# A change to a kernel

A Trainium2 kernel in raw Bass. Each change is traced through the code before it is run; then its result is given, and at the end why.

## The inputs

From the reference program:

~~~python
D_MODEL = 1024
BATCH = 1
SEQ = 1024
DEPTH = 1
DEC_BATCH = 8
DEC_SEQ = 1
PAST_LEN = 8192
PAGE_SIZE = 128
CONV_W = D_MODEL // 2
CONV_K = 3
GLA_HEADS = 4
GLA_V = D_MODEL // 2
GLA_K = GLA_V // 2
GLA_DK = GLA_K // GLA_HEADS
GLA_DV = GLA_V // GLA_HEADS
GLA_RANK = 16
GLA_TAU = 16.0
GLA_CHUNK = 64
MIX_W = CONV_W + GLA_V
IN_COLS = 3 * CONV_W + 2 * GLA_K + 2 * GLA_V + GLA_RANK
IN_SPLITS = (CONV_W, 2 * CONV_W, 3 * CONV_W, 3 * CONV_W + GLA_K, 3 * CONV_W + 2 * GLA_K,
             3 * CONV_W + 2 * GLA_K + GLA_V, 3 * CONV_W + 2 * GLA_K + 2 * GLA_V)
N_MEM = 256
MEM_HEADS = 4
MEM_DH = D_MODEL // MEM_HEADS
N_GROUPS = 4
EXP_PER_GROUP = 4
N_EXPERTS = N_GROUPS * EXP_PER_GROUP
TOP_K_INNER = 2
EXPERT_FF = 256
EPS = 1e-6
kernel_name = "hymba_conv_gla_hiermoe_step"
~~~

The reference program's inputs, by name, type and shape:

~~~text
x_prompt: float32 [1, 1024, 1024]
x_sample: float32 [8, 1, 1024]
state_conv: float32 [1, 8, 2, 512]
state_gla: float32 [1, 8, 4, 64, 128]
cache_mem_k: float32 [1, 8, 256, 4, 256]
cache_mem_v: float32 [1, 8, 256, 4, 256]
mem_prompt: float32 [1, 256, 1024]
norm_mix: float32 [1, 1024]
w_in: float32 [1, 1024, 3088]
conv_w: float32 [1, 3, 512]
gla_gate_up: float32 [1, 16, 256]
gla_gate_b: float32 [1, 256]
gla_out_norm: float32 [1, 512]
w_out: float32 [1, 1024, 1024]
norm_mem: float32 [1, 1024]
w_q: float32 [1, 1024, 1024]
w_k: float32 [1, 1024, 1024]
w_v: float32 [1, 1024, 1024]
w_o: float32 [1, 1024, 1024]
norm_ffn: float32 [1, 1024]
router_group: float32 [1, 1024, 4]
router_group_b: float32 [1, 4]
router_expert: float32 [1, 4, 1024, 4]
router_expert_b: float32 [1, 4, 4]
w_gate: float32 [1, 16, 1024, 256]
w_up: float32 [1, 16, 1024, 256]
w_down: float32 [1, 16, 256, 1024]
norm_final: float32 [1024]
~~~

## The kernel

This version passes the check below. Parts that the changes do not touch are left out, as marked.

~~~python
import math
from contextlib import ExitStack
import concourse.bass as bass
from concourse import mybir
F32 = mybir.dt.float32
F32R = mybir.dt.float32r
BF16 = mybir.dt.bfloat16
I32 = mybir.dt.int32
U32 = mybir.dt.uint32
ALU = mybir.AluOpType
ACT = mybir.ActivationFunctionType
AX = mybir.AxisListType
P = 128
def build(nc, x_prompt, x_sample, state_conv, state_gla, cache_mem_k, cache_mem_v, mem_prompt,
# ... lines 15 to 18 left out
    D = x_prompt.shape[2]
    KB = D // P
    SEQ = x_prompt.shape[1]
    DB = x_sample.shape[0]
    NT = SEQ // P
    TILES = NT + 1
    COLS = SEQ + DB
# ... lines 26 to 29 left out
    HEADS, DK, DV = 4, 64, 128
    QB = HEADS * DK // P
    VB = HEADS * DV // P
# ... lines 33 to 37 left out
    NG, EG = 4, 4
    NE = NG * EG
    FF = w_gate.shape[3]
    EPS = 1e-6
    EXTRA = P // NG
    CAP = P + EXTRA - DB
# ... lines 44 to 51 stand in the diff
    assert COLS < TOKB
    WR = 6
# ... lines 54 to 59 left out
    def add(kind, i, w, c0, n=P):
# ... lines 61 to 110 left out
    order = [("mem", t) for t in range(MB)]
# ... lines 112 to 159 left out
    def token_stage(stage):
        HALF = KB // 2
        seq = [("tok", (stage, 0, 0, HALF)), ("tok", (stage, 1, 0, HALF)),
# ... lines 163 to 167 left out
        for t in range(2, NT if stage == 2 else 0):
# ... lines 169 to 177 left out
            if t == NT - 1:
                seq.append(("places", 0))
            seq += [("tok", (stage, t, KB - 2, KB)), ("rsum", t - 1), ("norm", stage * TILES + t)]
            if t == SPLIT_T:
# ... lines 182 to 189 stand in the diff
    order += token_stage(1)
    order.insert(order.index(("norm", TILES + 1)), ("split", at[("mq", 0)]))
# ... lines 192 to 208 left out
        one, two = t + 1 < NT, t + 2 < NT
# ... lines 210 to 218 left out
    own = token_stage(2)
# ... lines 220 to 226 left out
    with ctx:
        def sb(name, shape, dt=F32):
            return ctx.enter_context(nc.sbuf_tensor(name, shape, dt))
# ... lines 230 to 238 left out
        d_x2 = dram("d_x2", [COLS, D])
# ... lines 240 to 248 left out
        base, tot = {}, 0
# ... lines 250 to 252 left out
        arena_at = nc.sbuf_base
# ... lines 254 to 266 left out
        def region(k, off=0, n=None, parts=P):
            n = sizes[k] - off if n is None else n
            assert off + n <= sizes[k], (k, off, n)
            return arena[0:parts, base[k] + off:base[k] + off + n]
        ident = sb("ident", [P, P])
        ones = sb("ones", [P, P])
        tri = sb("tri", [P, P], F32R)
        ones_r = sb("ones_r", [P, P], F32R)
# ... lines 275 to 310 left out
        vtm = region("vtm").rearrange("p (t n) -> p t n", t=TILES)
# ... lines 312 to 315 left out
        S = region("S").rearrange("p (s k v) -> p s k v", s=4, k=QB)
        gain = region("qe", 0, D)
        TW = COLS + 2
        tmp = [region("tmp", i * TW, TW) for i in range(4)]
# ... lines 320 to 324 left out
        lrT = region("qk", 3 * COLS, COLS, STACK)
        tri_f = region("qk", 2 * KB * D + W_OFF - 2 * D - base["qk"], P)
# ... lines 327 to 333 stand in the diff
        mv_sb = region("vtm", KB * MEM, MB * D).rearrange("p (m d) -> p m d", m=MB)
        kprod = region("vtm", KB * MEM + MB * D, DH)
        pTz = region("vtm", KB * MEM + MB * D, MB * DB * DB * MH).rearrange("p (m b e) -> p m b e", m=MB, b=DB)
# ... lines 337 to 342 left out
        on = region("tmp", 3 * TW, HEADS * DV).rearrange("p (q k v) -> p q k v", q=2, k=QB)
# ... lines 344 to 349 left out
        G = [pb("G0", [P, 3, 512]), pb("G1", [P, 3, 512])]
        T = pb("T", [P, 2, 512])
        OUT = [G[0][:, 1:3, :], G[1][:, 1:3, :]]
        lower4 = T[:, :, 0:QB * P].rearrange("p q (k n) -> p q k n", k=QB)
        back = G[1][:, 1:3, :]
# ... lines 355 to 403 left out
        links = {}
        def chain(eng, sm):
            count = [0]
            def link(ins):
                count[0] += 1
                ins.then_inc(sm, 1)
                eng.wait_ge(sm, count[0])
# ... lines 411 to 460 left out
        hT = [place(base["zb"] + i * D, D).rearrange("p (k n) -> p k n", k=KB) for i in range(2)]
# ... lines 462 to 467 left out
        fgain = place(base["qe"] + 3 * D, D)
        xg = [place(tot - (2 - i) * D, D) for i in range(2)]
# ... lines 470 to 480 left out
        tabr = nc.alloc_sbuf_tensor_at("tabr", [P, 4 * KB * P], F32R, offset=act_at + 4 * 2 * KB * COLS)
        taken = [0]
        def take(n, of=tabs):
            taken[0] += n
            assert taken[0] <= 4 * KB * P
            return of[:, taken[0] - n:taken[0]]
        def t3(ap, a):
            return ap.rearrange("p (a b) -> p a b", a=a)
        PARTS = ((0, SPLIT_T), (SPLIT_T, NT), (NT, TILES))
        OH = [take(2 * (b - a) * NE).rearrange("p (c t e) -> p c t e", c=2, e=NE) for a, b in PARTS]
        M = t3(take(TILES * NE, tabr), TILES)
        Mp = t3(take(TILES * NE, tabr), TILES)
        sel = t3(take(TILES * NE), TILES)
        eq = t3(take(TILES * NE), TILES)
        NA, NB, NC = 2 * SPLIT_T, 2 * (NT - SPLIT_T), 2 * (TILES - NT)
        pr_ = take(3 * NA * NE)
        run = t3(pr_[:, 0:TILES * NE], TILES)
# ... lines 498 to 509 stand in the diff
        work = nc.alloc_sbuf_tensor_at("work", [P, SEQ // 2], F32, offset=smask_at)
        used = [0]
        def vec(name, *shape):
            n = math.prod(shape)
            used[0] += n
            assert used[0] <= SEQ // 2, name
            flat = work[:, used[0] - n:used[0]]
            return flat if len(shape) == 1 else (t3(flat, shape[0]) if len(shape) == 2 else
                                                 flat.rearrange("p (a b c) -> p a b c", a=shape[0], b=shape[1]))
# ... lines 519 to 525 left out
        kst = const("kst", 3, NE)
        dph = const("dph", NE)
        fld = vec("fld", 3, 2, TILES)
# ... lines 529 to 535 stand in the diff
        assert 3 * COLUMNS <= P
        tci = sb("tci", [P, NE], I32)
        stepi = sb("stepi", [P, COLUMNS], I32)
        posi = sb("posi", [P, P], I32)
        toki = sb("toki", [P, TILES], I32)
        tidx = sb("tidx", [P, COLUMNS], I32)
        accx = sb("accx", [P, COLUMNS], I32)
        outx = sb("outx", [P, COLUMNS], I32)
        outs = sb("outs", [P, COLUMNS], I32)
        tab_oid = sb("tab_oid", [P, OVER], I32)
        tab_nov = sb("tab_nov", [P, 1], I32)
# ... lines 547 to 555 stand in the diff
        HTp = G[0][:, 1, 0:FF].rearrange("p (k n) -> p k n", k=FF // P)
        Y = G[1][:, 1:3, :]
# ... lines 558 to 573 left out
            sp.dma_start(caches[V_IN[b]], cache_mem_v[0, b].rearrange("(m p) h d -> p m (h d)", p=P)).then_inc(vc_in[V_IN[b]], 16)
        def all_out(eng, n):
# ... lines 576 to 596 stand in the diff
            for p in range(WR, NE):
                sp.wait_ge(s["moe_done"], last_step(p - WR) + 1)
                load_expert(sp, p)
            extra = overflow_count(sp)
            with sp.If(extra > 0):
                for c in range(OVER):
                    with sp.If(extra > c):
                        x = bass.ds(sp.value_load(tab_oid[0:1, c:c + 1], min_val=0, max_val=NE - 1), 1)
                        gu, dn = weights(0)
                        sp.wait_ge(s["moe_done"], MAIN + c)
                        sp.dma_start(gu[:, 0], w_gate[0, x].rearrange("o (p k) f -> p (o k) f", p=P)).then_inc(wt_in[0], 16)
                        sp.dma_start(gu[:, 1], w_up[0, x].rearrange("o (p k) f -> p (o k) f", p=P)).then_inc(wt_in[0], 16)
                        sp.dma_start(dn, w_down[0, x].rearrange("o (p k) d -> p (o k) d", p=P)).then_inc(wt_in[0], 16)
            all_out(sp, MAIN)
        def pool_moe(pool):
            pool.wait_ge(s["l_ids"], 1)
# ... lines 613 to 615 left out
            pool.wait_ge(s["xg_z"], 1)
            def reach(st):
# ... lines 618 to 624 stand in the diff
                                        bounds_check=n - 1, oob_is_err=False).then_inc(s[f"xg_in{st % 2}"], 16)
            def gather_x(st):
                if st == 0:
                    pool.wait_ge(s["xg_z"], 2)
                if st >= 2:
                    pool.wait_ge(s["y_rdy"], st - 1)
                if st >= 3:
                    pool.wait_ge(s[f"acc_out{(st - 3) % 2}"], 16 * ((st - 3) // 2 + 1))
                n = reach(st)
                pool.indirect_dma_start(out=xr[st % 2], out_offset=None, in_=d_x2[0:n, :],
                                        in_offset=bass.IndirectOffsetOnAxis(ap=tidx[:, st:st + 1].bitcast(U32), axis=0),
                                        bounds_check=n - 1, oob_is_err=False).then_inc(s[f"xr_in{st % 2}"], 16)
            def scatter_acc(st):
                pool.wait_ge(s["y_rdy"], st + 1)
                pool.indirect_dma_start(out=d_x2, out_offset=bass.IndirectOffsetOnAxis(ap=accx[:, st:st + 1].bitcast(U32), axis=0),
                                        in_=acc[st % 2], in_offset=None, bounds_check=COLS - 1,
                                        oob_is_err=False).then_inc(s[f"acc_out{st % 2}"], 16)
            def scatter_out(st):
                pool.wait_ge(s["fin_rdy"], st - NG)
# ... lines 644 to 648 left out
                                        oob_is_err=False).then_inc(s[f"y_out{st % 2}"], 16)
            gather_h(0)
# ... lines 651 to 661 stand in the diff
                if st + 4 < MAIN:
                    gather_h(st + 4)
                scatter_acc(st)
# ... lines 665 to 679 left out
        def pe_rank(pe, h):
            t0, t1 = PARTS[h]
# ... lines 682 to 691 stand in the diff
            pe.wait_ge(s["r_pt"], h + 1)
            if h == 0:
                pe.wait_ge(s["res_done"], TILES + NT)
            for t in range(t0, t1):
                for c in range(2):
# ... lines 697 to 702 stand in the diff
                for i in range(2 * TILES):
                    c, t = divmod(i, TILES)
                    ins = pe.matmul(FLD, at_pos[0:rows[t], c, t, :], stF[0:rows[t], i, :], start=(i == 0), stop=(i == 2 * TILES - 1))
                ins.then_inc(s["l_F"], 1)
# ... lines 707 to 721 stand in the diff
                    for q, p in enumerate(ps):
                        r = slice(q * EXTRA, (q + 1) * EXTRA)
# ... lines 724 to 749 left out
                    pe.wait_ge(wt_in[slot_of(p)], 48 * (p // WR + 1))
            transpose_rows(0)
# ... lines 752 to 758 stand in the diff
                weights_here(st)
                gate_up(st, experts_of(st))
# ... lines 761 to 768 left out
            with pe.If(extra > 0):
                for c in range(OVER):
                    with pe.If(extra > c):
                        transpose_rows(MAIN + c)
                        pe.wait_ge(wt_in[0], 48 * (SLOT0_LOADS + c + 1))
                        gate_up(MAIN + c, [0])
                        hid_transpose(MAIN + c)
# ... lines 776 to 783 stand in the diff
            def hidden(st):
                act.wait_ge(s["ht_done"], st + 1)
                act.copy(hidT[st % 2], HTp).then_inc(s["hidT_rdy"], 1)
            def squares(st):
                act.wait_ge(s["y_rdy"], st + 1)
                if st - 2 > NG:
                    act.wait_ge(s[f"y_out{st % 2}"], 32 * len([t for t in range(st % 2, st, 2) if t > NG]))
                act.activation(fin[st % 2], acc[st % 2], ACT.Square, accum_out=cst[:, st, 0:1]).then_inc(s["c_sq"], 1)
                act.wait_ge(s["c_sq"], st - NG)
# ... lines 793 to 814 left out
        def bc(ap, shape):
            return ap.to_broadcast(shape)
# ... lines 817 to 848 left out
        def dve_choose(dve, h):
            link = links["dve"]
            v = nc.vector
            t0, t1 = PARTS[h]
            n = t1 - t0
            dve.wait_ge(s["r_L"], t1)
# ... lines 855 to 869 left out
            for c in range(2):
                first_of(sl, mx[:, c, t0:t1], eq[:, t0:t1, :], run[:, t0:t1, :], mask16[:, t0 * NE:t1 * NE], OH[h][:, c])
                if c == 0:
# ... lines 873 to 879 stand in the diff
                    elif t > t0:
# ... lines 881 to 889 stand in the diff
                link(v.reduce_sum(fld[:, f, :, t0:t1], prodK[h][:, f].rearrange("p (c t) e -> p c t e", c=2), AX.X))
        def dve_places(dve, h):
            link = links["dve"]
            v = nc.vector
            t0, t1 = PARTS[h]
# ... lines 895 to 915 stand in the diff
            link(v.tensor_single_scalar(p_, p_, P - 1, ALU.bitwise_and))
            link(v.scalar_tensor_tensor(c_, r, float(P), dc, ALU.is_ge, ALU.mult))
# ... lines 918 to 939 stand in the diff
            link(v.tensor_tensor_scan(oend, bc(stepf[:, 1:2], [P, NE]), tcf, 0.0, ALU.mult, ALU.add))
            link(v.tensor_tensor(obase, oend, tcf, ALU.subtract))
# ... lines 942 to 945 left out
        def dve_moe(dve):
            link = links["dve"]
            v = nc.vector
            def product(st):
                dve.wait_ge(s["sg_done"], st + 1)
                if st >= 2:
# ... lines 952 to 958 stand in the diff
            link(v.reciprocal(wsel[:, 0, :], wt1))
# ... lines 960 to 963 left out
            link(v.tensor_single_scalar(pos, pos, 7, ALU.logical_shift_right))
            link(v.scalar_tensor_tensor(tq, pos, float(MAIN), obv, ALU.add, ALU.add))
# ... lines 966 to 972 stand in the diff
                wait_x_out(dve, t)
            n = 2 * TILES
            def each(ap, m):
                return bc(ap.rearrange("p c t -> p (c t)").unsqueeze(2), [P, n, m])
# ... lines 977 to 988 stand in the diff
            link(v.scalar_tensor_tensor(outx[:, :], later, -float(PAD), tidx[:, :], ALU.mult, ALU.add))
# ... lines 990 to 996 stand in the diff
            link(v.reduce_sum(tq.rearrange("p c t -> p (c t)")[:, 0:OVER], cmp_, AX.X))
            link(v.tensor_copy(tab_oid[:, :], tq.rearrange("p c t -> p (c t)")[:, 0:OVER]))
            v.tensor_copy(tab_nov[:, :], oend[:, NE - 1:NE]).then_inc(s["l_tab"], 1)
            def combine(st):
# ... lines 1001 to 1004 left out
                dve.wait_ge(s[f"xr_in{b}"], 16 * (st // 2 + 1))
                if st >= 2:
                    dve.wait_ge(s[f"acc_out{b}"], 16 * (st // 2))
                v.scalar_tensor_tensor(acc[b].rearrange("p (a n) -> p a n", a=2), Y, wslot[:, st:st + 1],
                                       xr[b].rearrange("p (a n) -> p a n", a=2), ALU.mult, ALU.add).then_inc(s["y_rdy"], 1)
            def normed(st):
                b = st % 2
                if st == NG + 1:
                    dve.wait_ge(s["gain_in"], 16 * 4)
                dve.wait_ge(s["c_rt"], st - NG)
                link(v.reciprocal(cst[:, st, 0:1], cst[:, st, 2:3]))
                v.scalar_tensor_tensor(fin[b], acc[b], cst[:, st, 0:1], fgain, ALU.mult, ALU.mult).then_inc(s["fin_rdy"], 1)
# ... lines 1017 to 1032 left out
        def _(sp):
# ... lines 1034 to 1083 left out
            sp.dma_start(gain, norm_mix[0].partition_broadcast(P)).then_inc(s["gain_in"], 16)
# ... lines 1085 to 1089 left out
            for what, i in order:
# ... lines 1091 to 1099 left out
                elif what == "norm":
                    j, stage, t = nseq[i], i // TILES, i % TILES
                    if stage == 1:
                        sp.wait_ge(s["res_done"], t + 1)
                        sp.dma_start(drows(d_x1, t), xb[j % 2][0:rows[t], :]).then_inc(x_out[j % 2], 16)
# ... lines 1105 to 1116 stand in the diff
                    sp.wait_ge(s["mem_dve"], K_DVE)
                    sp.wait_ge(s["mem_act"], K_ACT)
# ... lines 1119 to 1121 left out
                elif what == "memout":
# ... lines 1123 to 1131 left out
                    sp.dma_start(d_mkT, region("vtm", MB * D, KB * MEM)).then_inc(s["mk_spill"], 16)
# ... lines 1133 to 1146 left out
                elif what == "ysplit":
                    sp.wait_ge(s["gs_o"], 1)
                    sp.wait_ge(s["gs_out"], 16 * 2 * QB)
                    sp.dma_start(gain, norm_mem[0].partition_broadcast(P)).then_inc(s["gain_in"], 16)
# ... lines 1151 to 1153 left out
                elif what == "caches":
# ... lines 1155 to 1157 left out
                    sp.dma_start(region("vtm", 0, KB * MEM), d_mkT).then_inc(s["mkv_in"], 16)
# ... lines 1159 to 1164 left out
                    sp.wait_ge(s["tok_done"], TILES)
# ... lines 1166 to 1170 left out
                elif what == "qh":
# ... lines 1172 to 1178 left out
                    sp.dma_start(qb[i % 2], d_q[i].partition_broadcast(P)).then_inc(s["q_io"], 16)
# ... lines 1180 to 1193 left out
                elif what == "gain3":
                    sp.wait_ge(s["q_o"], DB)
                    sp.dma_start(gain, norm_ffn[0].partition_broadcast(P)).then_inc(s["gain_in"], 16)
# ... lines 1197 to 1208 left out
        def _(pool):
# ... lines 1210 to 1215 left out
            pool.iota(toki[:, :], pattern=[[P, TILES]], base=0, channel_multiplier=1).then_inc(s["iota_rdy"], 1)
# ... lines 1217 to 1229 left out
        def _(pe):
# ... lines 1231 to 1282 left out
            def token_rows(stage, t, k0, k1):
                r, c0 = rows[t], t * P
                kind = ("out", "o")[stage - 1]
                if k0 == 0:
                    if stage == 2 and t == NT:
                        pe.wait_ge(s["r_pt"], 1)
                    if t >= 2:
                        pe.wait_ge(s["res_done"], (stage - 1) * TILES + t - 1)
                    elif stage == 1:
                        wait_third(pe, at[("g", VB - 1)], NCH - 1)
# ... lines 1293 to 1367 left out
            def router_sum(t):
# ... lines 1369 to 1371 left out
                pe.matmul(G[1][0:rows[t], 0, 0:20], rT[:, t % 2, 0:rows[t]], rsel[:, :], start=True, stop=True).then_inc(s["r_sum"], 1)
# ... lines 1373 to 1380 left out
            for what, i in order:
# ... lines 1382 to 1528 left out
                elif what == "gsb":
                    if i == 0:
                        pe.wait_ge(s["gs_a"], 1)
                        pe.wait_ge(s["st_ev"], 2)
# ... lines 1533 to 1539 stand in the diff
                    for k in range(QB):
                        for b in range(DB):
# ... lines 1542 to 1619 left out
        def _(act):
            link = chain(act, s["a_ch"])
            def split_hi(n):
                width = blocks[n][2]
                act.wait_ge(raw_in[raw_slot(n)], 16 * raw_loads(n))
                if mem_row[n]:
# ... lines 1626 to 1629 left out
                    act.copy(MEM_W[n % 4][0], raw_rows(n)).then_inc(s["hi_done"], 1)
                    return
                if v_rows[n]:
# ... lines 1633 to 1636 left out
                    act.copy(v_half(kinds[n][1], 0), raw_rows(n).rearrange("p (k n) -> p k n", k=2)).then_inc(s["hi_done"], 1)
# ... lines 1638 to 1646 left out
                act.copy(w_hi[:, nth[n] % 2, :, 0:width], raw[:, raw_slot(n), :, 0:width]).then_inc(s["hi_done"], 1)
            def split_rows_hi(n):
# ... lines 1649 to 1660 left out
                act.copy(wt[:, w_rows(kind, k), :], raw_rows(n)).then_inc(s["hi_done"], 1)
# ... lines 1662 to 1682 left out
            def third_out(n, c):
# ... lines 1684 to 1686 left out
                if kind == "cc":
# ... lines 1688 to 1692 left out
                    act.copy(tmp[1][:, 2 + c * CH:2 + (c + 1) * CH], gla_at[:, c, 0:CH]).then_inc(s["tf_a"], 1)
# ... lines 1694 to 1699 left out
                act.activation(tmp[1][:, third(c)], gla_at[:, c, 0:CH], ACT.Silu).then_inc(s["tf_a"], 1)
            def evac_fwd(f, t, col0, r):
                act.wait_ge(s["fwd_done"], f + 1)
                dst = mem_hi[f] if f < MB else act_hi[:, :, col0:col0 + r]
                act.copy(dst, fwd_at(f).rearrange("p a (k n) -> p (a k) n", n=P)[:, :, 0:r]).then_inc(s["nhi_done"], 1)
# ... lines 1705 to 1719 left out
            def late(i):
                j, stage, t = nseq[i], i // TILES, i % TILES
                f, r = MB + j, rows[t]
                if stage == 2:
# ... lines 1724 to 1726 left out
                    act.copy(h3T[j % 2][:, :, 0:r], fwd_at(f).rearrange("p a (k n) -> p (a k) n", n=P)[:, :, 0:r]).then_inc(s["nlo_done"], 1)
                else:
                    if stage == 1:
                        act.wait_ge(s["tok_done"], t + 1)
# ... lines 1731 to 1934 left out
        def _(dve):
            link = links["dve"] = chain(dve, s["d_ch"])
            v = nc.vector
            def split_lo(n):
# ... lines 1939 to 1948 left out
                if kinds[n][0] == "lr":
                    v.tensor_tensor(w_hi[:, nth[n] % 2, :, width:STACK], raw[:, raw_slot(n), :, 0:width], w_hi[:, nth[n] % 2, :, 0:width],
                                    ALU.subtract).then_inc(s["split_done"], 1)
                    return
                v.tensor_tensor(w_lo[:, nth[n] % 2, :, 0:width], raw[:, raw_slot(n), :, 0:width], w_hi[:, nth[n] % 2, :, 0:width],
                                ALU.subtract).then_inc(s["split_done"], 1)
            def split_rows_lo(n):
                j = w_rows(*kinds[n])
                dve.wait_ge(s["hi_done"], n + 1)
                v.tensor_tensor(wt[:, j + 1, :], raw_rows(n), wt[:, j, :], ALU.subtract).then_inc(s["split_done"], 1)
# ... lines 1959 to 1981 left out
            def conv(b):
                uu, y = tmp[1], feat[:, VB + b, :]
                wait_third(dve, at[("ch", b)], NCH - 1)
                if b == 0:
                    dve.wait_ge(s["const_in"], N_CONST)
                    v.tensor_tensor(rw[:, :, 0:20], rw[:, :, 0:20], bcast(gff[:, :].unsqueeze(2), [P, KB, 20]), ALU.mult).then_inc(s["rw_rdy"], 1)
# ... lines 1988 to 1998 left out
            def evac_lo(f, col0, r):
# ... lines 2000 to 2002 left out
                v.tensor_tensor(lo, fwd_at(f).rearrange("p a (k n) -> p (a k) n", n=P)[:, :, 0:r], hi, ALU.subtract).then_inc(s["nlo_done"], 1)
# ... lines 2004 to 2007 left out
            def residual(i):
# ... lines 2009 to 2012 left out
                dve.wait_ge(s["tok_done"], (stage - 1) * TILES + t + 1)
# ... lines 2014 to 2018 left out
            def norm_step(i):
# ... lines 2020 to 2028 left out
                if p == 0:
                    dve.wait_ge(s["gain_in"], 16 * (stage + 1))
# ... lines 2031 to 2038 left out
            def bcast(ap, shape):
                return ap.to_broadcast(shape)
# ... lines 2041 to 2043 left out
            for what, i in order:
# ... lines 2045 to 2076 left out
                elif what == "gate":
                    dve.wait_ge(s["masks_rdy"], 1)
                    for b in range(QB):
                        u = use_z(b)
                        dve.wait_ge(free[grp[u]], cnt[u] + 1)
                        v.scalar_tensor_tensor(tmp[b][:, 0:COLS], zT[:, b, :], -1.0, zT[:, b, :], ALU.mult, ALU.max).then_inc(s["z_abs"], 1)
# ... lines 2083 to 2086 left out
                elif what == "prep":
# ... lines 2088 to 2095 left out
                    v.tensor_tensor(c3(tmp[3]), bcast(z3[:, :, CHUNK - 1:CHUNK], [P, NCK, CHUNK]), z3, ALU.subtract).then_inc(s["p_d"], 1)
                    v.tensor_tensor(c3(tmp[1]), z3, bcast(z3[:, :, CHUNK // 2:CHUNK // 2 + 1], [P, NCK, CHUNK]), ALU.subtract).then_inc(s["p_d"], 1)
                    dve.wait_ge(s["p_e"], 4 * b + 1)
                    v.tensor_tensor(qe[:, b, :], qT[:, b, 0:SEQ], tmp[0][:, 0:SEQ], ALU.mult).then_inc(s["p_m"], 1)
# ... lines 2100 to 2103 left out
                    v.tensor_tensor(zT[:, b, 0:SEQ], kT[:, b, 0:SEQ], tmp[3][:, 0:SEQ], ALU.mult).then_inc(s["p_m"], 1)
                    dve.wait_ge(s["p_e"], 4 * b + 3)
                    dve.wait_ge(s["p_m"], 4 * b + 1)
                    v.tensor_tensor(qT[:, b, 0:SEQ], qT[:, b, 0:SEQ], tmp[2][:, 0:SEQ], ALU.mult).then_inc(s["p_m"], 1)
                    dve.wait_ge(s["p_e"], 4 * b + 4)
                    dve.wait_ge(s["p_m"], 4 * b + 2)
                    v.tensor_tensor(kT[:, b, 0:SEQ], kT[:, b, 0:SEQ], tmp[1][:, 0:SEQ], ALU.mult).then_inc(s["p_m"], 1)
# ... lines 2111 to 2134 left out
                elif what == "go":
# ... lines 2136 to 2139 left out
                        dve.wait_ge(s["a_gt"], t)
                    v.tensor_tensor(on, heads_out, bcast(gst[:, 2 * HEADS:3 * HEADS].rearrange("p (q k) -> p q k", q=2).unsqueeze(3),
# ... lines 2142 to 2148 stand in the diff
                        for half in range(2):
                            r = slice(half * DK, (half + 1) * DK)
# ... lines 2151 to 2176 left out
                elif what == "yg":
                    dve.wait_ge(s["g_used"], NCH * VB)
# ... lines 2179 to 2184 left out
                elif what == "ys":
                    for p, (a, b, f) in enumerate(((0, CB, VB), (CB, KB - 1, 0), (KB - 1, KB, VB - 1))):
                        dve.wait_ge(s["ys_hi"], 3 * i + p + 1)
                        v.tensor_tensor(act_lo[:, a:b, third(i)], feat[:, f:f + b - a, third(i)], act_hi[:, a:b, third(i)],
                                        ALU.subtract).then_inc(s["ys_lo"], 1)
# ... lines 2190 to 2223 left out
                elif what == "pvk":
                    p, h = divmod(i, UP)
                    dve.wait_ge(s["s_pvhi"], i + 1)
                    v.tensor_tensor(act_lo[:, 2 * h:2 * h + 2, p * PT:(p + 1) * PT], pv_at[i % 2], act_hi[:, 2 * h:2 * h + 2, p * PT:(p + 1) * PT],
                                    ALU.subtract).then_inc(s["s_pvlo"], 1)
                elif what == "sout" and i == 1:
# ... lines 2230 to 2235 left out
                    dve.wait_ge(s["tok_done"], TILES)
# ... lines 2237 to 2239 left out
                elif what == "xgz":
                    v.memset(xr[1], 0.0)
                    link(v.memset(xg[0], 0.0))
                    v.memset(xg[1], 0.0).then_inc(s["xg_z"], 1)
# ... lines 2244 to 2280 left out
~~~

## The check

Each version is built for the chip and then run in the instruction-level simulator with its race detector on. The run must end, and the outputs must be finite and agree with the reference within bounds. A version can fail by a data race, a semaphore race, a deadlock, NaN or inf, wrong values, a read of memory that it has not written, or a refusal by the build. The simulator fills memory that was never written with NaN and refuses most reads of bytes that still belong to an earlier tile.

## Change 1, to the kernel above

~~~diff
--- before.py
+++ after.py
@@ -44,8 +44,8 @@
     MAIN = EG * (NG + 1)
     OVER = max(-(-2 * COLS // (CAP + 1)) + 1, 2 * -(-(COLS - CAP) // P))
     COLUMNS = MAIN + OVER
-    PLACE = (0, 1, 3, 4)
-    SHARED = 2
+    PLACE = (0, 1, 2, 3)
+    SHARED = 4
     SPLIT_T = 5
     PAD = 1 << 14
     TOKB = 1 << 11
@@ -182,8 +182,8 @@
                 seq.append(("choose", 0))
         if stage == 2:
             t = NT
-            seq += [("tok", (stage, t, 0, 3)), ("fwd", (stage, t - 1)), ("tok", (stage, t, 3, 4)), ("route", t - 1),
-                    ("tok", (stage, t, 4, 5)), ("rsum", t - 1), ("choose", 1), ("ids", 0), ("tok", (stage, t, 5, KB)),
+            seq += [("tok", (stage, t, 0, 2)), ("fwd", (stage, t - 1)), ("tok", (stage, t, 2, 3)), ("route", t - 1),
+                    ("tok", (stage, t, 3, 4)), ("rsum", t - 1), ("choose", 1), ("ids", 0), ("tok", (stage, t, 4, KB)),
                     ("rank", 1), ("places", 1), ("ids", 1), ("norm", stage * TILES + t), ("fwd", (stage, t)), ("route", t), ("rsum", t)]
         return seq
     order += [("ysplit", 0)] + [("split", at[("out", k)]) for k in range(4, KB)]
@@ -327,7 +327,9 @@
         TW = COLS + 2
         S0 = region("qe").rearrange("p (k b v) -> p k b v", k=QB, b=DB)
         KV = region("zb", 0, QB * DB * DV).rearrange("p (k b v) -> p k b v", k=QB, b=DB)
-        sel_g = region("tmp", 0, DB * P, DB).rearrange("q (b p) -> q b p", b=DB)
+        v_own = nc.alloc_sbuf_tensor_at("v_own", [DB, 2, VB * P], F32R, offset=arena_at + 4 * base["tmp"])
+        assert 2 * VB * P <= TW
+        one_of = sb("one_of", [DB, DB], F32R)
         qs = region("S", 0, D, DB)
         cache = [region("tmp", i * MB * D, MB * D).rearrange("p (m d) -> p m d", m=MB) for i in range(2)]
         mkT = region("vtm", 0, KB * MEM).rearrange("p (k m) -> p k m", k=KB)
@@ -498,12 +500,11 @@
         prodK = [t3(pr_, 3).rearrange("p f (i e) -> p f i e", e=NE), t3(pr_[:, 0:3 * NB * NE], 3).rearrange("p f (i e) -> p f i e", e=NE),
                  t3(pr_[:, 0:3 * NC * NE], 3).rearrange("p f (i e) -> p f i e", e=NE)]
         prodR = [pr_[:, 0:NA * NE], pr_[:, 0:NB * NE]]
-        st1 = [take(NA * MAIN, tabr).rearrange("p (c t n) -> p c t n", c=2, n=MAIN),
-               take(NB * MAIN, tabr).rearrange("p (c t n) -> p c t n", c=2, n=MAIN),
-               take(NC * MAIN, tabr).rearrange("p (c t n) -> p c t n", c=2, n=MAIN)]
+        st1 = [take(n * NE, tabr).rearrange("p (c t n) -> p c t n", c=2, n=NE) for n in (NA, NB)]
         at_pos = take(2 * TILES * P, tabr).rearrange("p (c t n) -> p c t n", c=2, n=P)
         whigh = take(2 * TILES, tabr).rearrange("p (c t) -> p c t", c=2)
-        FW = OVER + 3 * COLUMNS
+        FW = OVER + 3 * COLUMNS + EG
+        FS = OVER + 3 * COLUMNS
         st2 = place(base["tmp"], 2 * TILES * COLUMNS).rearrange("p (i n) -> p i n", n=COLUMNS)
         stF = nc.alloc_sbuf_tensor_at("stF", [P, 2 * TILES, FW], F32R, offset=arena_at + 4 * (base["tmp"] + D))
         assert 2 * TILES * COLUMNS <= D and 2 * TILES * FW <= 3 * D
@@ -529,7 +530,7 @@
         rk, tq, col, wsel, wlow, vis, obv = (vec(n, 2, TILES) for n in ("rk", "tq", "col", "wsel", "wlow", "vis", "obv"))
         pos = sb("pos", [P, 2, TILES], I32)[...]
         stepf, posf, tokf = const("stepf", COLUMNS), const("posf", P), const("tokf", TILES)
-        idsA = vec("idsA", MAIN)
+        idsA = vec("idsA", NE)
         tcf, oend, obase = vec("tcf", NE), vec("oend", NE), vec("obase", NE)
         wslot = const("wslot", COLUMNS)
         cst = nc.alloc_sbuf_tensor_at("cst", [P, COLUMNS, 3], F32, offset=cmask_at)
@@ -547,9 +548,9 @@
         cmp_ = st2[:, 0:OVER, 0:NE]
         RANK = [G[0][:, 1, 0:(NA // 2) * NE], G[1][:, 1, 0:(NB // 2) * NE]]
         TOTAL = G[1][:, 1, 256:256 + NE]
-        IDS = [G[1][:, 2, h * MAIN:(h + 1) * MAIN] for h in range(3)]
-        shared_cols = tidx[:, 0:MAIN].rearrange("p (i j) -> p i j", j=NG + 1)[:, :, SHARED]
-        shared_ids = IDS[2].rearrange("p (i j) -> p i j", j=NG + 1)[:, :, SHARED]
+        IDS = [G[1][:, 2, h * NE:(h + 1) * NE] for h in range(2)]
+        of_step = tidx[:, 0:MAIN].rearrange("p (i j) -> p i j", j=NG + 1)
+        assert PLACE == tuple(range(NG)) and SHARED == NG
         FLD = G[0][:, 2, 128:128 + FW]
         GU = [G[0][:, 0, :], G[1][:, 0, :]]
         XT = T
@@ -576,21 +577,24 @@
             for b in range(2):
                 eng.wait_ge(s[f"acc_out{b}"], 16 * len(range(b, n, 2)))
                 eng.wait_ge(s[f"y_out{b}"], 32 * len([t for t in range(b, n, 2) if t > NG]))
-        def load_expert(sp, p):
+        def load_expert(sp, p, parts=(0, 1, 2)):
             e = p % NG * EG + p // NG
             gu, dn = weights(p)
             sem_in = wt_in[slot_of(p)]
-            sp.dma_start(gu[:, 0], w_gate[0, e].rearrange("(p k) f -> p k f", p=P)).then_inc(sem_in, 16)
-            sp.dma_start(gu[:, 1], w_up[0, e].rearrange("(p k) f -> p k f", p=P)).then_inc(sem_in, 16)
-            sp.dma_start(dn, w_down[0, e].rearrange("(p k) d -> p k d", p=P)).then_inc(sem_in, 16)
+            if 0 in parts:
+                sp.dma_start(gu[:, 0], w_gate[0, e].rearrange("(p k) f -> p k f", p=P)).then_inc(sem_in, 16)
+            if 1 in parts:
+                sp.dma_start(gu[:, 1], w_up[0, e].rearrange("(p k) f -> p k f", p=P)).then_inc(sem_in, 16)
+            if 2 in parts:
+                sp.dma_start(dn, w_down[0, e].rearrange("(p k) d -> p k d", p=P)).then_inc(sem_in, 16)
         def sp_moe(sp):
-            sp.wait_ge(s["tok_done"], 2 * TILES)
-            sp.dma_start(fgain, norm_final.partition_broadcast(P)).then_inc(s["gain_in"], 16)
             for b in range(2):
                 sp.wait_ge(s[f"xg_in{b}"], 16)
-                sp.wait_ge(s[f"xr_in{b}"], 16)
+            load_expert(sp, 1, (2,))
+            sp.wait_ge(s["tok_done"], 2 * TILES)
             load_expert(sp, 2)
             load_expert(sp, 3)
+            sp.dma_start(fgain, norm_final.partition_broadcast(P)).then_inc(s["gain_in"], 16)
             sp.wait_ge(s["l_F"], 1)
             for p in range(4, WR):
                 load_expert(sp, p)
@@ -618,7 +622,7 @@
                 return COLS if st < MAIN and st % (NG + 1) == SHARED else SEQ
             def gather_h(st):
                 if st >= 2:
-                    pool.wait_ge(s["tx_done"], st - 1)
+                    pool.wait_ge(s["tx_done"], 2 * (st - 1))
                 n = reach(st)
                 pool.indirect_dma_start(out=xg[st % 2], out_offset=None, in_=d_h3[0:n, :],
                                         in_offset=bass.IndirectOffsetOnAxis(ap=tidx[:, st:st + 1].bitcast(U32), axis=0),
@@ -651,11 +655,10 @@
             gather_h(1)
             gather_x(0)
             gather_x(1)
-            pool.wait_ge(s["l_ids"], 2)
+            gather_h(2)
+            gather_h(3)
             wait_h_out(pool, 3 * TILES - 1)
             wait_x_out(pool, 3 * TILES - 1)
-            gather_h(2)
-            gather_h(3)
             pool.wait_ge(s["l_tab"], 1)
             extra = overflow_count(pool)
             for st in range(MAIN):
@@ -682,10 +685,14 @@
             pe.wait_ge(s["r_M"], h + 1)
             pe.wait_ge(s["res_done"], TILES + (NT - 1, NT)[h])
             n = (t1 - t0) * NE
-            if h == 1:
-                pe.matmul(TOTAL, ones_r[:, :], Mp[:, NT, :], start=True, stop=True)
             pe.matmul(RANK[h][:, 0:n], tri[:, :], M[:, t0:t1, :].rearrange("p a b -> p (a b)"), start=True, stop=False)
-            ins = pe.matmul(RANK[h][:, 0:n], ones_r[:, :], Mp[:, t0:t1, :].rearrange("p a b -> p (a b)"), start=False, stop=True)
+            if h == 0:
+                ins = pe.matmul(RANK[h][:, 0:n], ones_r[:, :], Mp[:, t0:t1, :].rearrange("p a b -> p (a b)"), start=False, stop=True)
+            else:
+                for t in range(t0, t1 - 1):
+                    pe.matmul(RANK[h][:, (t + 1 - t0) * NE:n], ones_r[:, :], M[:, t:t + 1, :].to_broadcast([P, t1 - 1 - t, NE]),
+                              start=False, stop=False)
+                ins = pe.matmul(RANK[h][:, 0:n], ones_r[:, :], Mp[:, t0:t0 + 1, :].to_broadcast([P, t1 - t0, NE]), start=False, stop=True)
             ins.then_inc(s["r_rank"], 1)
         def pe_ids(pe, h):
             t0, t1 = PARTS[h]
@@ -697,6 +704,11 @@
                     ins = pe.matmul(IDS[h], at_pos[0:rows[t], c, t, :], st1[h][0:rows[t], c, t - t0, :],
                                     start=(t == t0 and c == 0), stop=(t == t1 - 1 and c == 1))
             ins.then_inc(s["l_id"], 1)
+            if h == 1:
+                pe.matmul(TOTAL, ones_r[:, :], Mp[:, t0, :], start=True, stop=False)
+                for t in range(t0, t1):
+                    ins = pe.matmul(TOTAL, ones_r[:, :], M[:, t, :], start=False, stop=(t == t1 - 1))
+                ins.then_inc(s["l_id"], 1)
         def pe_moe(pe):
             def fields():
                 pe.wait_ge(s["r_F"], 1)
@@ -707,15 +719,17 @@
             def transpose_rows(st):
                 b = st % 2
                 pe.wait_ge(s[f"xg_in{b}"], 16 * (st // 2 + 1))
-                if st >= 1:
-                    pe.wait_ge(s["hT_rdy"], st)
-                for k in range(KB):
-                    ins = pe.transpose(XT[:, k // 4, (k % 4) * P:(k % 4 + 1) * P], xg[b].rearrange("t (p k) -> t k p", k=KB)[:, k, :], ident[:, :])
-                ins.then_inc(s["tx_done"], 1)
+                for a in range(2):
+                    if st >= 1:
+                        pe.wait_ge(s["hT_rdy"], 2 * st - 1 + a)
+                    for k in range(4 * a, 4 * a + 4):
+                        ins = pe.transpose(XT[:, a, (k % 4) * P:(k % 4 + 1) * P], xg[b].rearrange("t (p k) -> t k p", k=KB)[:, k, :], ident[:, :])
+                    ins.then_inc(s["tx_done"], 1)
             def gate_up(st, ps):
                 b = st % 2
-                pe.wait_ge(s["hT_rdy"], st + 1)
                 for k in range(KB):
+                    if k % 4 == 0:
+                        pe.wait_ge(s["hT_rdy"], 2 * st + 1 + k // 4)
                     if len(ps) == 1:
                         ins = pe.matmul(GU[b], hT[b][:, k, :], weights(ps[0])[0][:, :, k, :], start=(k == 0), stop=(k == KB - 1))
                         continue
@@ -752,7 +766,6 @@
             weights_here(0)
             gate_up(0, experts_of(0))
             transpose_rows(1)
-            pe_ids(pe, 2)
             for st in range(1, MAIN):
                 if st == MAIN - 1:
                     extra = overflow_count(pe)
@@ -776,8 +789,9 @@
                         down(MAIN + c, [0])
         def act_moe(act):
             def rows_in(st):
-                act.wait_ge(s["tx_done"], st + 1)
-                act.copy(hT[st % 2], XT[:, :, :].rearrange("p a (k n) -> p (a k) n", n=P)).then_inc(s["hT_rdy"], 1)
+                for a in range(2):
+                    act.wait_ge(s["tx_done"], 2 * st + 1 + a)
+                    act.copy(hT[st % 2][:, 4 * a:4 * a + 4, :], XT[:, a, :].rearrange("p (k n) -> p k n", n=P)).then_inc(s["hT_rdy"], 1)
             def gate(st):
                 act.wait_ge(s["gu_done"], st + 1)
                 act.activation(sg[st % 2], GU[st % 2][:, 0:FF], ACT.Silu).then_inc(s["sg_done"], 1)
@@ -873,7 +887,7 @@
                     link(v.scalar_tensor_tensor(sl, OH[h][:, 0], -2e30, sl, ALU.mult, ALU.add))
             if h < 2:
                 last = v.tensor_tensor(M[:, t0:t1, :], OH[h][:, 0], OH[h][:, 1], ALU.add)
-                for t in range(t0, t1 + 1):
+                for t in range(t0, t1 + 1 if h == 0 else 0):
                     if t == 0:
                         link(last)
                         last = v.tensor_scalar(Mp[:, 0, :], M[:, 0, :], 0.0, None, ALU.mult)
@@ -881,9 +895,17 @@
                         link(last)
                         last = v.tensor_tensor(Mp[:, t, :], Mp[:, t - 1, :], M[:, t - 1, :], ALU.add)
                 last.then_inc(s["r_M"], 1)
+                v.tensor_tensor(st1[h], OH[h], bc(tokf[:, t0:t1].unsqueeze(1).unsqueeze(3), [P, 2, n, NE]), ALU.mult)
             else:
                 v.tensor_tensor(dlt, mx[:, 1, :], mx[:, 0, :], ALU.subtract)
                 v.tensor_tensor(ee, L[:, :, 0:NG], bc(gmx.unsqueeze(2), [P, TILES, NG]), ALU.subtract).then_inc(s["r_ge"], 1)
+            if h != 1:
+                dve_steps(dve, h)
+        def dve_steps(dve, h):
+            link = links["dve"]
+            v = nc.vector
+            t0, t1 = PARTS[h]
+            n = t1 - t0
             ohf = OH[h].rearrange("p c t e -> p (c t) e")
             link(v.tensor_tensor(prodK[h], bc(ohf.unsqueeze(1), [P, 3, 2 * n, NE]), bc(kst.unsqueeze(2), [P, 3, 2 * n, NE]), ALU.mult))
             for f in range(3):
@@ -895,21 +917,22 @@
             n = t1 - t0
             def cut(ap):
                 return ap[:, :, t0:t1]
-            def mark(p_, c_):
-                link(v.tensor_tensor(st1[h], bc(c_.unsqueeze(3), [P, 2, n, MAIN]), bc(stepf[:, 0:MAIN].unsqueeze(1).unsqueeze(1), [P, 2, n, MAIN]), ALU.is_equal))
-                link(v.tensor_tensor(st1[h], st1[h], bc(tokf[:, t0:t1].unsqueeze(1).unsqueeze(3), [P, 2, n, MAIN]), ALU.mult))
-                v.tensor_tensor(at_pos[:, :, t0:t1, :], bc(p_.unsqueeze(3), [P, 2, n, P]), bc(posf.unsqueeze(1).unsqueeze(1), [P, 2, n, P]),
-                                ALU.is_equal).then_inc(s["r_pt"], 1)
-            if h == 2:
-                link(v.tensor_tensor(cut(col), cut(fld[:, 1]), cut(fld[:, 2]), ALU.add))
-                link(v.scalar_tensor_tensor(cut(pos), cut(fld[:, 0]), float(EXTRA - DB + TOKB - SEQ),
-                                            bc(tokf[:, NT:TILES].unsqueeze(1), [P, 2, n]), ALU.add, ALU.add))
-                mark(cut(pos), cut(col))
-                return
             dve.wait_ge(s["r_rank"], h + 1)
             link(v.tensor_tensor(prodR[h].rearrange("p (c x) -> p c x", c=2), OH[h].rearrange("p c t e -> p c (t e)"),
                                  bc(RANK[h].unsqueeze(1), [P, 2, n * NE]), ALU.mult))
             link(v.reduce_sum(cut(rk), prodR[h].rearrange("p (c t e) -> p c t e", c=2, e=NE), AX.X))
+            v.tensor_tensor(at_pos[:, :, t0:t1, :], bc(cut(rk).unsqueeze(3), [P, 2, n, P]), bc(posf.unsqueeze(1).unsqueeze(1), [P, 2, n, P]),
+                            ALU.is_equal).then_inc(s["r_pt"], 1)
+        def dve_all_places(dve):
+            link = links["dve"]
+            v = nc.vector
+            def cut(ap):
+                return ap[:, :, 0:NT]
+            def own(ap):
+                return ap[:, :, NT:TILES]
+            v.tensor_tensor(own(col), own(fld[:, 1]), own(fld[:, 2]), ALU.add)
+            v.scalar_tensor_tensor(own(pos), own(fld[:, 0]), float(EXTRA - DB + TOKB - SEQ),
+                                   bc(tokf[:, NT:TILES].unsqueeze(1), [P, 2, 1]), ALU.add, ALU.add)
             r, x32, c0, dc, q_, p_, c_ = cut(rk), cut(fld[:, 0]), cut(fld[:, 1]), cut(fld[:, 2]), cut(tq), cut(pos), cut(col)
             link(v.scalar_tensor_tensor(q_, r, float(P), x32, ALU.is_ge, ALU.mult))
             link(v.tensor_tensor(p_, q_, r, ALU.add))
@@ -918,22 +941,23 @@
             link(v.tensor_tensor(c_, c_, c0, ALU.add))
             link(v.tensor_scalar(q_, r, float(CAP), 1000.0, ALU.is_ge, ALU.mult))
             link(v.tensor_tensor(c_, c_, q_, ALU.add))
-            mark(p_, c_)
+            v.tensor_tensor(at_pos, bc(pos.unsqueeze(3), [P, 2, TILES, P]), bc(posf.unsqueeze(1).unsqueeze(1), [P, 2, TILES, P]), ALU.is_equal)
         def dve_ids(dve, h):
             link = links["dve"]
             v = nc.vector
             dve.wait_ge(s["l_id"], h + 1)
             if h == 0:
                 link(v.tensor_scalar(idsA, IDS[0], float(TOKB), None, ALU.add))
-            elif h == 1:
-                v.tensor_tensor(tidx[:, 0:MAIN], IDS[1], idsA, ALU.add).then_inc(s["l_ids"], 1)
             else:
-                v.tensor_tensor(shared_cols, shared_ids, shared_cols, ALU.add).then_inc(s["l_ids"], 1)
+                v.tensor_tensor(of_step[:, :, 0:NG], IDS[1].rearrange("p (i g) -> p i g", g=NG), idsA.rearrange("p (i g) -> p i g", g=NG),
+                                ALU.add).then_inc(s["l_ids"], 1)
         def dve_over(dve):
             link = links["dve"]
             v = nc.vector
             v.memset(rk[:, :, NT:TILES], 0.0)
             v.memset(obv[:, :, NT:TILES], 0.0)
+            dve_steps(dve, 1)
+            dve.wait_ge(s["l_id"], 3)
             link(v.tensor_scalar(tci[:, :], TOTAL, float(CAP), float(P - 1 - CAP), ALU.max, ALU.add))
             link(v.tensor_single_scalar(tci[:, :], tci[:, :], 7, ALU.logical_shift_right))
             link(v.tensor_copy(tcf, tci[:, :]))
@@ -952,7 +976,7 @@
                     dve.wait_ge(s["ht_done"], st - 1)
                 v.tensor_tensor(hid[st % 2], GU[st % 2][:, FF:2 * FF], sg[st % 2], ALU.mult).then_inc(s["hid_done"], 1)
             dve_choose(dve, 2)
-            dve_places(dve, 2)
+            dve_all_places(dve)
             dve.wait_ge(s["r_exp"], 1)
             link(v.reduce_sum(gsm, ee, AX.X))
             link(v.scalar_tensor_tensor(wt1, dlt, 1.0, gsm, ALU.add, ALU.mult))
@@ -966,7 +990,6 @@
             link(v.tensor_tensor(col, col, tq, ALU.min))
             v.tensor_tensor(vis[:, 0, :], col[:, 0, :], col[:, 1, :], ALU.is_gt)
             v.tensor_tensor(vis[:, 1, :], col[:, 1, :], col[:, 0, :], ALU.is_gt)
-            dve_ids(dve, 2)
             product(0)
             for t in (3 * TILES - 1, 3 * TILES - 2):
                 wait_h_out(dve, t)
@@ -977,12 +1000,16 @@
             link(v.tensor_tensor(st2, each(col, COLUMNS), bc(stepf.unsqueeze(1), [P, n, COLUMNS]), ALU.is_equal))
             v.tensor_tensor(stF[:, :, OVER:OVER + COLUMNS], st2, each(vis, COLUMNS), ALU.mult)
             v.tensor_tensor(stF[:, :, OVER + COLUMNS:OVER + 2 * COLUMNS], st2, each(whigh, COLUMNS), ALU.mult)
-            v.tensor_tensor(stF[:, :, OVER + 2 * COLUMNS:FW], st2, each(wlow, COLUMNS), ALU.mult)
+            v.tensor_tensor(stF[:, :, OVER + 2 * COLUMNS:FS], st2, each(wlow, COLUMNS), ALU.mult)
             for c in range(2):
+                v.tensor_tensor(stF[:, c * TILES:(c + 1) * TILES, FS:FW],
+                                st2[:, c * TILES:(c + 1) * TILES, 0:MAIN].rearrange("p n (i j) -> p n i j", j=NG + 1)[:, :, :, SHARED],
+                                bc(tokf.unsqueeze(2), [P, TILES, EG]), ALU.mult)
                 ins = v.tensor_tensor(stF[:, c * TILES:(c + 1) * TILES, 0:OVER], st2[:, c * TILES:(c + 1) * TILES, MAIN:COLUMNS],
                                       bc(tokf.unsqueeze(2), [P, TILES, OVER]), ALU.mult)
             ins.then_inc(s["r_F"], 1)
             dve.wait_ge(s["l_F"], 1)
+            v.tensor_scalar(of_step[:, :, SHARED], FLD[:, FS:FW], float(TOKB), None, ALU.add)
             link(v.tensor_scalar(tidx[:, MAIN:COLUMNS], FLD[:, 0:OVER], float(TOKB), None, ALU.add))
             later = FLD[:, OVER:OVER + COLUMNS]
             v.scalar_tensor_tensor(accx[:, :], later, float(PAD), tidx[:, :], ALU.mult, ALU.add)
@@ -990,7 +1017,7 @@
             link(v.tensor_scalar(outx[:, :], outx[:, :], float(PAD), None, ALU.add))
             link(v.tensor_scalar(outs[:, :], outx[:, :], -float(SEQ), None, ALU.add))
             link(v.tensor_single_scalar(outs[:, :], outs[:, :], 2 * PAD - 1, ALU.bitwise_and))
-            link(v.tensor_copy(wslot, FLD[:, OVER + 2 * COLUMNS:FW]))
+            link(v.tensor_copy(wslot, FLD[:, OVER + 2 * COLUMNS:FS]))
             v.tensor_tensor(wslot, FLD[:, OVER + COLUMNS:OVER + 2 * COLUMNS], wslot, ALU.add).then_inc(s["l_tab"], 1)
             link(v.tensor_tensor(cmp_, bc(oend.unsqueeze(1), [P, OVER, NE]), bc(stepf[:, 0:OVER].unsqueeze(2), [P, OVER, NE]), ALU.is_le))
             link(v.tensor_tensor(cmp_, cmp_, bc(dph.unsqueeze(1), [P, OVER, NE]), ALU.mult))
@@ -1105,12 +1132,14 @@
                     if stage == 2:
                         if t == NT - 1:
                             sp.wait_ge(s["tok_done"], TILES + NT)
-                            load_expert(sp, 0)
-                            load_expert(sp, 1)
+                            load_expert(sp, 0, (0, 1))
                         sp.wait_ge(s["res_done"], TILES + t + 1)
                         sp.dma_start(drows(d_x2, t), xb[j % 2][0:rows[t], :]).then_inc(x_out[j % 2], 16)
                         sp.wait_ge(s["h_done"], j + 1)
                         sp.dma_start(drows(d_h3, t), hb[j % 2][0:rows[t], :]).then_inc(h_out[j % 2], 16)
+                        if t == NT - 1:
+                            load_expert(sp, 0, (2,))
+                            load_expert(sp, 1, (0, 1))
                     if j + 2 < len(norm_seq) and norm_seq[j + 2] // TILES == stage:
                         load_x(norm_seq[j + 2])
                 elif what == "kout":
@@ -1533,7 +1562,9 @@
                     for b in (i, i + 1):
                         if b >= 2:
                             pe.wait_ge(s["gs_kv"], b - 1)
-                        pe.matmul(T[:, b % 2, :], sel_g[:, b, :], vtm[0:DB, NT, :], start=True,
+                        row = one_of[:, b:b + 1].to_broadcast([DB, P])
+                        pe.matmul(T[:, b % 2, :], row, v_own[:, 0, :], start=True, stop=False)
+                        pe.matmul(T[:, b % 2, :], row, v_own[:, 1, :], start=False,
                                   stop=True).then_inc(s["gs_bc"], 1)
                 elif what == "gso":
                     pe.wait_ge(s["gs_sn"], 1)
@@ -2142,7 +2173,9 @@
                                                          [P, 2, QB, DV]), ALU.mult).then_inc(s["a_norm"], 1)
                 elif what == "us":
                     dve.wait_ge(s["a_ds"], NT)
-                    v.tensor_copy(sel_g, bcast(ident[0:DB, 0:DB].unsqueeze(2), [DB, DB, P])).then_inc(s["gs_a"], 1)
+                    v.tensor_copy(one_of[:, :], ident[0:DB, 0:DB])
+                    link(v.tensor_copy(v_own[:, 0, :], vtm[0:DB, NT, :]))
+                    v.tensor_tensor(v_own[:, 1, :], vtm[0:DB, NT, :], v_own[:, 0, :], ALU.subtract).then_inc(s["gs_a"], 1)
                 elif what == "gsb":
                     for b in (i, i + 1):
                         dve.wait_ge(s["gs_bc"], b + 1)
~~~

### Trace

1. The hunks in order.
   - PLACE/SHARED: step numbers inside each block of five.
   - Token order of stage 2: cut points only.
   - `v_own`, `one_of` replace `sel_g` in the tmp region.
   - `st1` goes from MAIN to NE columns; FW grows by EG, with FS below it.
   - `idsA`, `IDS`, `of_step`.
   - `load_expert` in parts; `sp_moe` order, without the `xr_in` waits.
   - `tx_done` and `hT_rdy` now count two per step.
   - Pool: `l_ids` 2 dropped, `gather_h(2)`, `gather_h(3)` earlier.
   - `pe_rank` broadcasts; TOTAL moved into `pe_ids`.
   - DVE: `dve_steps`, `dve_all_places`, shared ids from FLD.
   - `gsb`: two F32R matmuls.

2. Sizes. NT=8, TILES=9, COLS=1032, CAP=152, MAIN=20, OVER=15, COLUMNS=35. FW=15+105+4=124 and FS=120. `2*TILES*FW`=2232 is below 3072. FLD covers columns 128..251 of one 512-column bank. The printed takes sum to 288+576+480+256+2304+18=3922, under 4096.

3. Can the half-step counters lock? Step 0: transposes give `tx_done` 1, 2; ACT copies give `hT_rdy` 1, 2; `gate_up(0)` waits 1 then 2. `transpose_rows(1)` waits `2*st-1+a` = 1, 2, which are the copies of those two banks. At step 19 it waits 37, 38, the copies of step 18. `gather_h(3)` waits `tx_done` 4, both halves of step 1. The halves of T are separate 2 KiB banks, so ACT on one and PE on the other do not collide. This closes.

4. Does RANK[1] still sum correctly? n=48. t=5 adds M[5] to columns 16:48 and t=6 adds M[6] to 32:48; Mp[5], written by the h=0 loop through t=5, is added to all three. The first matmul has start over 0:48. A 3-D moving operand into a 2-D output also appears in `GU[b]`. TOTAL = Mp[5]+M[5]+M[6]+M[7]. It shares RANK[1]'s bank, and its start clears bits there, but the Trainium skill's PSUM page says bits are cleared, not data. DVE has finished with RANK by `r_pt` 2, which `pe_ids(1)` awaits. `l_id` reaches 3 before DVE reads TOTAL.

5. Is `at_pos` overwritten under PE? `dve_all_places` runs after `dve_ids(1)`, which waited for `l_id` 2, so the IDS matmuls are complete. FLD reads it after `r_F`. Tile NT is first written there, before that read.

6. Are ids in the right columns? `IDS[1].rearrange("p (i g)")` needs routing columns in i-major order. `load_expert` maps p to `p % NG * EG + p // NG`, and `dph` turns a count of columns into an expert id, consistent with a permuted order. `of_step[:, :, SHARED]` is filled from FLD before `l_tab`, and Pool issues `gather_h(4)` after that wait.

7. `v_own`: 2*512 floats occupy exactly the 1024 columns `sel_g` had, under the same `a_ds` wait. `one_of` and both halves are written before `gs_a`, which PE awaits. The hi and lo products accumulate into one bank. The order of the writer of `vtm[0:DB, NT]` against DVE lies in lines left out.

8. Expert loads: each slot still gets 48 per load. p=6 needs steps 0..4 complete, while steps 5 and 6 use p=4 and 5, so no cycle is seen; `last_step` is in lines left out. Dropping `xr_in` leaves `xg_in` and `tok_done` 18 for `load_expert(2)` and `load_expert(3)`.

9. Now the step order itself. A token uses two experts of one group, i1 < i2. At each visit `combine` adds to `xr`, fetched by `gather_x` from `d_x2`, and at the first visit `scatter_acc` writes the sum back. The second visit must see the first. What orders them? `pool.wait_ge(s[f"acc_out{(st - 3) % 2}"], 16 * ((st - 3) // 2 + 1))`. Thus `gather_x(st)` waits for the scatter of step st-3 and no later one. Visits must be at least three steps apart.

10. Before: PLACE (0,1,3,4), SHARED 2. The nearest pairs are shared 5i+2 to group 0 at 5i+5, distance 3, and place 5i+4 to the next shared step 5i+7, distance 3. The rule was met exactly.

11. After: a token of rank 128..151 in expert i of group 0 goes to shared step 5i+4. If its second expert is i+1 with rank below 128, it comes again at 5i+5, distance 1. For group 1 the distance is 2. Take step 4 then 5: `gather_x(5)` waits `y_rdy` 4 and the scatter of step 2. `scatter_acc(4)` waits `y_rdy` 5. Does another line hold the gather back? The printed waits do not, though the Pool loop's issue position is in lines left out. A buffered schedule frees `xr[1]` when `combine(3)` is done, so the gather of step 5 can go out before `combine(4)` completes. Even in the opposite issue order, the Trainium skill's DMA page says two DMAs are not ordered without a completion semaphore.

12. What follows? `xr` for step 5 would hold the row of `d_x2` without expert i's share; `combine(5)` would add only the second expert. `vis` marks step 5 as the later visit, so that row becomes the output. It is finite and lacks one expert's term.

13. Does such a token occur? There are 2048 prompt choices over 16 experts, 128 on average, so ranks above 127 are to be expected in several experts. About a third of such tokens of expert i would pair with i+1. Decode rows always use shared steps, five apart, and are safe.

14. Weighing. The counters, banks and tables close. The broken distance is the fault met. The passing version already left `scatter_acc(3)` and `gather_x(5)` unordered over the declared whole of `d_x2`, on disjoint rows, so a detector working by declared ranges would have refused it; stale values at the comparison are likelier than a race report, which remains second. The forecast is wrong values, with doubt over the unseen Pool loop and the drawn routing.

Verdict before the run: it gives wrong values (chance of passing: 20 in 100).

### Result

The version failed with a data race.

~~~text
RaceCondition: Single-core race (core 0)
WRITE(d_x2) without proper synchronization with prior op READ(d_x2) that updates xr_in1 to 48, but this WRITE only waited on xr_in1 >= 32. Both are SDMA packets (numbered per (queue, engine) ring, over the whole run, in the order their producers registered them): prior is packet #17 on SWDGE queue 0 (qPoolDynamic) engine 9; current is packet #19 on SWDGE queue 0 (qPoolDynamic) engine 0: different SDMA engines of one queue, and nothing but a waited semaphore orders packets across engines. Remedy: wait the earlier DMA's semaphore before issuing the later one, or keep every packet of one destinat [cut]
Prior Instruction I-945 :  PL DMACopy out=[dt.float32@misc_53_set+8984:[[13080, 128], [1, 1024]]] in=[dt.float32@d_x2_set:[[1024, 1024], [1, 1024]], dt.uint32@tidx_set+5:[[35, 128], [1, 1]], R[Pool_val_1023_943]] queue=qPoolDynamic mode=Copy oob_is_err=False cce_op=AluOpType.bypass single_packet=False ant_dge_precooked=False  update:S[xr_in1]+=16
Current Instruction I-953 :  PL DMACopy out=[dt.float32@d_x2_set:[[1024, 1032], [1, 1024]]] in=[dt.float32@misc_53_set+2800:[[13080, 128], [1, 1024]], dt.uint32@accx_set+4:[[35, 128], [1, 1]], R[Pool_val_1031_951]] queue=qPoolDynamic mode=Copy oob_is_err=False cce_op=AluOpType.bypass single_packet=False ant_dge_precooked=False  update:S[acc_out0]+=16
~~~

## Trying a fix

Steps 9 to 11 found it: `tidx_set+5` is `gather_x(5)`, raising `xr_in1` to 48; `accx_set+4` is `scatter_acc(4)`, which waited only for 32. `PLACE` and `SHARED` set the shared step one before group 0. The message's Remedy is cut. Distance three is needed again.

~~~diff
--- before.py
+++ after.py
@@ -45,6 +45,6 @@
     OVER = max(-(-2 * COLS // (CAP + 1)) + 1, 2 * -(-(COLS - CAP) // P))
     COLUMNS = MAIN + OVER
-    PLACE = (0, 1, 2, 3)
-    SHARED = 4
+    PLACE = (0, 1, 3, 4)
+    SHARED = 2
     SPLIT_T = 5
     PAD = 1 << 14
@@ -551,5 +551,5 @@
         IDS = [G[1][:, 2, h * NE:(h + 1) * NE] for h in range(2)]
         of_step = tidx[:, 0:MAIN].rearrange("p (i j) -> p i j", j=NG + 1)
-        assert PLACE == tuple(range(NG)) and SHARED == NG
+        assert PLACE == (0, 1, 3, 4) and SHARED == 2
         FLD = G[0][:, 2, 128:128 + FW]
         GU = [G[0][:, 0, :], G[1][:, 0, :]]
@@ -656,9 +656,9 @@
             gather_x(0)
             gather_x(1)
-            gather_h(2)
-            gather_h(3)
             wait_h_out(pool, 3 * TILES - 1)
             wait_x_out(pool, 3 * TILES - 1)
             pool.wait_ge(s["l_tab"], 1)
+            gather_h(2)
+            gather_h(3)
             extra = overflow_count(pool)
             for st in range(MAIN):
@@ -711,5 +711,9 @@
                 ins.then_inc(s["l_id"], 1)
         def pe_moe(pe):
+            fields_done = []
             def fields():
+                if fields_done:
+                    return
+                fields_done.append(1)
                 pe.wait_ge(s["r_F"], 1)
                 for i in range(2 * TILES):
@@ -767,4 +771,5 @@
             gate_up(0, experts_of(0))
             transpose_rows(1)
+            fields()
             for st in range(1, MAIN):
                 if st == MAIN - 1:
@@ -950,6 +955,8 @@
                 link(v.tensor_scalar(idsA, IDS[0], float(TOKB), None, ALU.add))
             else:
-                v.tensor_tensor(of_step[:, :, 0:NG], IDS[1].rearrange("p (i g) -> p i g", g=NG), idsA.rearrange("p (i g) -> p i g", g=NG),
-                                ALU.add).then_inc(s["l_ids"], 1)
+                for g in (0, 2):
+                    ins = v.tensor_tensor(of_step[:, :, PLACE[g]:PLACE[g] + 2], IDS[1].rearrange("p (i g) -> p i g", g=NG)[:, :, g:g + 2],
+                                          idsA.rearrange("p (i g) -> p i g", g=NG)[:, :, g:g + 2], ALU.add)
+                ins.then_inc(s["l_ids"], 1)
         def dve_over(dve):
             link = links["dve"]
~~~

Shared step 2 restores distance three, and the id write skips its column. That column is now filled from `FLD`, so `gather_h(2)` and `gather_h(3)` follow `l_tab`. `fields()` moves ahead of the loop, so it surely precedes `transpose_rows(2)`, which waits on a gather that itself waits for `l_tab`; the left-out call becomes empty. The main risks are an ACT order in left-out lines that holds back `r_exp`, and a second fault of the change that the race hid. Chance of passing: 73 in 100.

The patched version passed the check.

The pass bears out the restored distance of three: a cure, not run on a chip. The change's early issue of `gather_h(2)` and `gather_h(3)` before `l_tab` is given up. The patch puts both gathers after `l_tab`, but the forecast's reason, ids filled from `FLD`, holds for `gather_h(2)` only: step 3's ids come with `l_ids`. The earlier `fields()` guards against a guessed order in left-out lines; no run tested it alone.

## Why change 1 failed

Sharing a queue does not order packets across its engines; as the message puts it, nothing but a waited semaphore does, and the Trainium skill's page on DMA agrees. Before the change, any two `MAIN` steps that could share a row lay at least three apart, the distance that the wait in `gather_x` covers.

A chip would be harmed: step 5 needs step 4's sum, yet its read is issued before that write, so the later output would likely lose one expert's term.

The trace in hindsight. Steps 9 to 11 reached the pair and the missing wait. Step 14 forecast the wrong outcome. It argued that "a detector working by declared ranges would have refused it", and put the race second.

That premise pointed the other way. The passing kernel already leaves `gather_x(5)` unordered with `scatter_acc(3)`, and also with `scatter_acc(4)`, over the same declared `d_x2`. Its pass shows that whole declared ranges do not raise the error, so disjoint rows most likely protected it. Once steps 4 and 5 share rows, a detector that sees rows would report that pair before any comparison of outputs.

Step 6 rightly placed `gather_h(4)`, the shared step's gather, after `l_tab`. That order moves with the numbering. With the shared ids taken from `FLD`, the shared step's gather of `d_h3` has to follow `l_tab`, so going back to `SHARED = 2` meant moving `gather_h(2)` in the patched version.

To carry over. When steps that gather and scatter rows of one DRAM tensor are renumbered, recompute the shortest distance between steps that can share a row and compare it with the scatter each gather waits for. With the race detector on, forecast an unordered overlap as a race before wrong values.
